# A change to a kernel

A Trainium2 kernel in raw Bass. Each change is traced through the code before it is run; then its result is given, and at the end why.

## The inputs

From the reference program:

~~~python
D_MODEL = 1024
BATCH = 1
SEQ = 2048
DEPTH = 1
DEC_BATCH = 8
DEC_SEQ = 4
PAST_LEN = 16384
PAGE_SIZE = 128
MIX_W = D_MODEL
H_GLA = 4
DV_GLA = MIX_W // 2 // H_GLA
DK_GLA = DV_GLA // 2
GLA_RANK = 16
GLA_TAU = 16.0
H_GDN = 4
DK_GDN = MIX_W // 2 // H_GDN
DV_GDN = DK_GDN
GDN_CONV_W = 4
D_FF = ((8 * D_MODEL // 3) + 127) // 128 * 128
FFN_CONV_W = 3
CHUNK = 32
EPS = 1e-6
GLA_QK = H_GLA * DK_GLA
GLA_V = H_GLA * DV_GLA
GDN_QK = H_GDN * DK_GDN
GDN_V = H_GDN * DV_GDN
GDN_CONV_C = 2 * GDN_QK + GDN_V
IN_SIZES = [GLA_QK, GLA_QK, GLA_V, GLA_V, GLA_RANK, GDN_CONV_C, GDN_V, H_GDN, H_GDN]
N_IN = sum(IN_SIZES)
IN_IDX = list(np.cumsum(IN_SIZES)[:-1].tolist())
kernel_name = "hymba_gla_gdn_convffn_step"
_drawn_inputs = setup_inputs
def setup_inputs(seed: int = 0) -> dict:
    key = jax.random.key(seed)
    ks = jax.random.split(key, 24)
    nrm = jax.random.normal
    f32 = jnp.float32
    dt_min, dt_max = 0.001, 0.1
    dt0 = jnp.exp(jax.random.uniform(ks[13], (DEPTH, H_GDN), f32) * (np.log(dt_max) - np.log(dt_min)) + np.log(dt_min))
    return {
        "x_prompt": nrm(ks[0], (BATCH, SEQ, D_MODEL), f32),
        "x_sample": nrm(ks[1], (DEC_BATCH, DEC_SEQ, D_MODEL), f32),
        "state_gla": 0.3 * nrm(ks[2], (DEPTH, DEC_BATCH, H_GLA, DK_GLA, DV_GLA), f32),
        "state_gdn": 0.1 * nrm(ks[3], (DEPTH, DEC_BATCH, H_GDN, DK_GDN, DV_GDN), f32),
        "state_gdn_conv": nrm(ks[4], (DEPTH, DEC_BATCH, GDN_CONV_W - 1, GDN_CONV_C), f32),
        "state_ffn_conv": nrm(ks[5], (DEPTH, DEC_BATCH, FFN_CONV_W - 1, 2 * D_FF), f32),
        "norm1_g": 1.0 + 0.02 * nrm(ks[6], (DEPTH, D_MODEL), f32),
        "w_in": nrm(ks[7], (DEPTH, D_MODEL, N_IN), f32) * D_MODEL ** -0.5,
        "gla_w_a2": nrm(ks[8], (DEPTH, GLA_RANK, GLA_QK), f32) * GLA_RANK ** -0.5,
        "gla_b_a": 0.1 * nrm(ks[9], (DEPTH, GLA_QK), f32),
        "gla_norm_g": 1.0 + 0.02 * nrm(ks[10], (DEPTH, DV_GLA), f32),
        "gdn_conv_w": nrm(ks[11], (DEPTH, GDN_CONV_W, GDN_CONV_C), f32) * GDN_CONV_W ** -0.5,
        "gdn_a_log": jnp.log(jax.random.uniform(ks[12], (DEPTH, H_GDN), f32, 1.0, 16.0)),
        "gdn_dt_bias": dt0 + jnp.log(-jnp.expm1(-dt0)),
        "gdn_norm_g": 1.0 + 0.02 * nrm(ks[14], (DEPTH, DV_GDN), f32),
        "w_out": nrm(ks[15], (DEPTH, MIX_W, D_MODEL), f32) * MIX_W ** -0.5,
        "norm2_g": 1.0 + 0.02 * nrm(ks[16], (DEPTH, D_MODEL), f32),
        "w_up": nrm(ks[17], (DEPTH, D_MODEL, 2 * D_FF), f32) * D_MODEL ** -0.5,
        "ffn_conv_w": nrm(ks[18], (DEPTH, FFN_CONV_W, 2 * D_FF), f32) * FFN_CONV_W ** -0.5,
        "w_down": nrm(ks[19], (DEPTH, D_FF, D_MODEL), f32) * D_FF ** -0.5,
        "norm_f_g": 1.0 + 0.02 * nrm(ks[20], (D_MODEL,), f32),
    }
def setup_inputs(seed=0):
    import zlib
    import numpy as np
    out = dict(_drawn_inputs(seed))
    spreads = {}
    factors = {'gla_norm_g': 6.229, 'gdn_norm_g': 7.196, 'norm2_g': 2.864, 'norm_f_g': 2.95}
    for name, (base, spread) in spreads.items():
        noise = np.random.default_rng([zlib.crc32(name.encode()), seed]).standard_normal(out[name].shape)
        drawn = base * np.exp(spread * noise) if base else spread * noise
        out[name] = __import__('jax').numpy.asarray(drawn.astype(out[name].dtype))
    for name, factor in factors.items():
        out[name] = (out[name] * factor).astype(out[name].dtype)
    return out
~~~

## The kernel

This version passes the check below. Parts that the changes do not touch are left out, as marked.

~~~python
import math
from contextlib import ExitStack
from functools import partial
from itertools import product as every
import concourse.bass as bass
from concourse import mybir
F32 = mybir.dt.float32
I32 = mybir.dt.int32
ALU = mybir.AluOpType
ACT = mybir.ActivationFunctionType
AX_X = mybir.AxisListType.X
D = 1024
T = 2048
NB, TS = 8, 4
S = NB * TS
C = 128
TILES = T // C
KT = D // C
# ... lines 19 to 22 left out
CT = QKV // C
NIN = 3608
GROUPS = 8
PARTS = 4 * GROUPS
GW = NIN // GROUPS
O_QA, O_VA, O_GA, O_LOW, O_QKV, O_Z, O_BETA, O_DEC = 0, 512, 1024, 1536, 1552, 3088, 3600, 3604
EPS = 1e-6
ABS_BITS = 0x7FFFFFFF
SPANS = [64, 32, 16, 8, 4, 2, 1]
NL = len(SPANS)
SAMPLE_LEVELS = [NL - 2, NL - 1]
E_LAST, E_ZERO = NL, NL + 1
LN_AND_EXP = "natural_log_exp_and_others"
NE = NL + 2
ROUND = 3
ROUNDS = (NL + ROUND) // ROUND
# ... lines 39 to 46 stand in the diff
X_PARTS = ((0, 0, B11), (1, 0, B21), (0, 1, T3), (1, 1, B22))
N0 = 256
def early(arena):
    xb = arena[:, A_X:A_X + 7 * 4 * 528].rearrange("p (b k n) -> p b k n", b=7, k=4)
    wu = arena[:, A_WU:A_WU + 2 * KT * C].rearrange("p (e k c) -> p e k c", e=2, k=KT)
    cwt = arena[:, A_TAPS:A_TAPS + 2 * FT * 19].rearrange("p (c r) -> p c r", r=19)
    return xb, wu, cwt
def sample_states(arena):
    return [arena[:, at:at + n * NB * DV].rearrange("p (h b v) -> p h b v", h=n, b=NB) for at, n in ((0, 2), (4096, H))]
def mixers(nc, arena, s_states_out, x_prompt, x_sample, x_t, state_gla, state_gdn, state_conv, norm1_g, w_in, w_a2, b_a,
           gla_g, conv_w, a_log, dt_bias, gdn_g, w_out, norm2_g, resid, hn_t,
           gla_p, gdn_p, conv_p, conv_s, w_up, ffn_taps):
    with ExitStack() as ctx:
        def sb(name, shape, dt=F32):
            return ctx.enter_context(nc.sbuf_tensor(name, shape, dt))
        bank = [ctx.enter_context(nc.psum_tensor(f"mixer_bank{i}", [C, 512], F32)) for i in range(8)]
        w = arena[:, :].rearrange("p (k n) -> p k n", k=KT)
        ident = sb("ident", [C, C])
# ... lines 65 to 72 left out
        g1 = sb("g1", [C, KT])
        g2 = sb("g2", [C, KT])
# ... lines 75 to 83 left out
        xc = sb("xc", [C, KT, C])
# ... lines 85 to 87 left out
        hs = yo[:, :].rearrange("p (k i) -> p k i", k=KT)
# ... lines 89 to 95 left out
        hnt = sb("hnt", [C, KT, C])
# ... lines 97 to 115 left out
        junk = cx[:, 0:KT, 3:3 + C]
        cv = sb("cv", [C, CT, C])
        th = sb("th", [C, CT, C])
# ... lines 119 to 127 left out
        qe_, ex_, th_ = (v[:].rearrange("p l g i -> p (l g i)") if v is not th else
                         v[:].rearrange("p c i -> p (c i)") for v in (qe, ex, th))
# ... lines 130 to 136 left out
        osq = [cv[:, 8:12, :], kb]
# ... lines 138 to 142 left out
        def after_w(at_, n, *dims):
            v = arena[:, at_:at_ + n]
            names = " ".join("abc"[:len(dims)])
            return v.rearrange(f"p ({names}) -> p {names}", **dict(zip("abc", dims)))
        hs_gla, hs_gdn = sample_states(arena)
# ... lines 148 to 150 left out
        mk_gdn = arena[:, 2048:3072].rearrange("p (b v) -> p b v", b=NB)
        mv_gla = [v.rearrange("p (b v) -> p b v", v=DV) for v in
                  (hnt[0:S, :, :].rearrange("p k i -> p (k i)"), xt[0:S, :], arena[0:S, 3072:4096],
                   arena[0:S, A_MV_GLA:A_MV_GLA + 512],
# ... lines 155 to 162 left out
        xb, wu0, cwt = early(arena)
        taken = []
        def sem(name):
            taken.append(ctx.enter_context(nc.semaphore(name)))
            return taken[-1]
# ... lines 168 to 324 left out
        def level_out(a, l, e, N):
            n = N // 2 if l < NL else N
            c0 = 128 * (a % ROUND) if l < NL else 256
            return bank[5 + 2 * e][0:N, c0:c0 + 2 * (64 if l < NL else 128)]\
# ... lines 329 to 340 left out
        def _(sp):
# ... lines 342 to 345 left out
            for half, loaded in enumerate((s_w_half, s_w_loaded[0])):
                ks = slice(half * KT // 2, (half + 1) * KT // 2)
# ... lines 348 to 369 left out
            def wo_chunk(j, i):
                e, k = divmod(i % 16, KT)
# ... lines 372 to 414 left out
            sp.dma_start(xc[:, :, 0:S], x_columns[:, :, T:T + S]).then_inc(s_xc_loaded, 16)
# ... lines 416 to 434 left out
            for g in range(2):
                for half, part, slot in X_PARTS:
                    c0 = 2 * N0 * g + N0 * part
                    sp.dma_start(xb[:, slot, :, g * N0:(g + 1) * N0],
                                 hn_out[:, half * KT // 2:(half + 1) * KT // 2, c0:c0 + N0])\
# ... lines 440 to 481 left out
            sp.dma_start(resid[T:T + S, :], yo[0:S, :]).then_inc(s_resid_stored, 16)
            sp.wait_ge(s_hs_made, YT)
            sp.dma_start(hn_out[:, :, T:T + S], hs[:, :, 0:S]).then_inc(s_states_out, 16)
# ... lines 485 to 492 left out
        def _(gp):
            gp.memset(ident[:, :], 0.0).then_inc(s_ident_made, 1)
            gp.wait_ge(s_ident_made, 1)
            gp.affine_select(out=ident[:, :], in_=ident[:, :], compare_op=ALU.not_equal, fill=1.0, base=0,
# ... lines 497 to 527 left out
            gp.tensor_tensor(incl_s[:, :], ident[0:S, 0:S], level[0:S, la_, 0:S], ALU.add)\
# ... lines 529 to 569 left out
            def difference(out, a, b):
                for k in range(KT // 2):
# ... lines 572 to 575 left out
            difference(b[T1], b[T3], b[B11]).then_inc(s_early_step, 1)
# ... lines 577 to 584 left out
        def _(pe):
            def project(m, part, N):
# ... lines 587 to 600 left out
                for k in range(quarter * KT // 4, (quarter + 1) * KT // 4):
                    x = pe.matmul(bank[ring(g)][0:N, 0:GW], hnt[:, k, 0:N], w[:, k, g * GW:(g + 1) * GW],
                                  start=(k == 0), stop=(k == KT - 1))
                if quarter == 3:
                    x.then_inc(s_proj_done, 1)
            def project_sample(part):
                m = TILES + 1
                if part >= 2 * KT:
                    return
                r, k = divmod(part, KT)
# ... lines 611 to 613 left out
                if part == KT:
                    pe.wait_ge(s_out_out, 2 * m - 4)
                for g in range(4):
                    c0 = (4 * r + g) * GW
                    x = pe.matmul(bank[1 - r][S * g:S * g + S, 0:GW], hnt[:, k, 0:S], w[:, k, c0:c0 + GW],
                                  start=(k == 0), stop=(k == KT - 1))
                if k == KT - 1:
                    x.then_inc(s_proj_done, 4)
            def project_out(t, part, N, banks_free):
# ... lines 623 to 628 left out
                for k in range(quarter * KT // 4, (quarter + 1) * KT // 4):
                    i = 8 * e + k
                    pe.wait_ge(s_wo_loaded[i % 4], 64 * (t - 1) + 16 * (i // 4 + 1))
                    pe.matmul(bank[e if t == TILES else 0][0:N, :], mixt[k // H][:, k % H, 0:N], wo[i % 4][:, :],
                              start=(k == 0), stop=(k == KT - 1)).then_inc(s_wo_used, 1)
            def project_sample_out(first, last):
                for i in range(first, last):
# ... lines 636 to 642 left out
                    for half in range(2):
                        r = slice(S * (2 * e + half), S * (2 * e + half) + S)
                        x = pe.matmul(bank[0][r, 0:256], mixt[k // H][:, k % H, 0:S],
                                      chunk[:, 256 * half:256 * half + 256], start=(k == 0), stop=(k == KT - 1))
                    x.then_inc(s_wo_used, 1)
            def y_turn(t, N, half):
                if half == 0:
                    pe.wait_ge(s_yn_made, t)
                for k in range(4):
                    c0 = (4 * half + k) * C
                    x = pe.transpose(heads(half)[:, k, 0:N], yn[0:N, c0:c0 + C], ident[0:N, 0:N])
                x.then_inc((s_y_half_turned, s_y_turned)[half], 1)
            def turn_heads(t, N):
# ... lines 656 to 658 left out
                for g in range(4):
                    x = pe.transpose(heads(2)[:, g, 0:N], proj[0:N, g * C:(g + 1) * C], ident[0:N, 0:N])
# ... lines 661 to 663 left out
                pe.transpose(bank[6][0:RANK, 0:N], proj[0:N, O_LOW:O_LOW + RANK], ident[0:N, 0:N])\
                    .then_inc(s_turned, 1)
            def mixer(t, n, sample, fill, turn_y, following):
# ... lines 667 to 671 left out
                for p in range(3):
                    if p == 2:
                        pe.wait_ge(s_mix_out, 2 * t)
                    for g in range(4):
                        c0 = O_QKV + (4 * p + g) * C
                        x = pe.transpose(heads(3 + p)[:, g, 0:N], proj[0:N, c0:c0 + C], ident[0:N, 0:N])
# ... lines 678 to 728 left out
                for p in range(2):
# ... lines 730 to 733 left out
                    else:
                        x = pe.matmul(bank[3 + p][:, :], ones[:, :],
                                      th[:, 4 * p:4 * p + 4, :].rearrange("p h i -> p (h i)"),
# ... lines 737 to 740 left out
                for g in range(2):
                    x = pe.transpose(bank[6][0:N, 256 + g * C:256 + (g + 1) * C], kl[:, g, 0:N], ident[:, :])
                x.then_inc(s_kl_turned, 1)
                pe.wait_ge(s_norm_ln, n)
                for h in range(H):
                    x = pe.transpose(heads(4)[0:N, h, :], cv[:, 8 + h, 0:N], ident[:, :])
# ... lines 747 to 778 left out
                for h in range(H):
                    x = pe.transpose(heads(3)[0:N, h, :], cv[:, 4 + h, 0:N], ident[:, :])
                x.then_inc(s_k_turned, 1)
                for h in range(H):
                    x = pe.matmul(heads(5)[0:N, h, 0:N], cv[:, 4 + h, 0:N], cv[:, 4 + h, 0:N],
                                  start=True, stop=True)
                x.then_inc(s_kk_done, 1)
                for h in range(H):
                    x = pe.matmul(heads(7)[0:N, h, 0:N], cv[:, 4 + h, 0:N], cv[:, h, 0:N],
# ... lines 788 to 798 left out
                def turn_mixed(g):
# ... lines 800 to 802 left out
                    for h in range(H):
                        x = pe.transpose(heads(7 - 2 * g)[:, h, 0:N], osq[g][0:N, h, :], ident[0:N, 0:N])
# ... lines 805 to 815 left out
                for a, l in enumerate(reversed(levels)):
# ... lines 817 to 823 left out
                    for h in range(H):
                        if a:
                            x = block_products(a, l, heads(5)[0:N, h], ltm[0:N, h], xi[0:N, h], 0, N)
                        else:
                            x = pe.transpose(heads(5)[0:N, h, 0:N], ltm[0:N, h, 0:N], ident[0:N, 0:N])
                    x.then_inc(s_p_done, 1)
                    if a == NL - 1:
                        for h in range(H):
                            x = pe.transpose(heads(4)[0:N, h, 0:N], xi[0:N, h, 0:N], ident[0:N, 0:N])
# ... lines 833 to 855 left out
                    for h in range(H):
                        if a:
                            x = block_products(a, l, heads(4)[0:N, h], new[0:N, h], xit[0:N, h], 1, N)
                        else:
                            x = pe.transpose(heads(4)[0:N, h, 0:N], new[0:N, h, 0:N], ident[0:N, 0:N])
# ... lines 861 to 921 left out
                for h in range(H):
# ... lines 923 to 925 left out
                    pe.matmul(heads(3)[0:N, h, :], cv[:, h, 0:N], hgdn[:, h, :], start=True, stop=False)
# ... lines 927 to 957 left out
            for part in range(PARTS):
# ... lines 959 to 964 left out
                if part == 8:
                    pe.wait_ge(s_taps_loaded, 16 * 6)
                    for p in range(3):
                        for g in range(4):
                            x = pe.transpose(heads(5 + p)[:, g, 0:28], taps[p][0:28, g * C:(g + 1) * C],
                                             ident[0:28, 0:28])
# ... lines 971 to 1011 left out
        def _(act):
            act.preload_act_table_set(LN_AND_EXP)
            def front_norm(m, N, steps):
                if 0 in steps:
                    act.wait_ge(s_x_loaded, 16 * m)
                    act.activation(junk[0:N, :, :], xt[0:N, :].rearrange("p (k i) -> p k i", k=KT),
# ... lines 1018 to 1031 left out
            def y_square(t, N):
                act.wait_ge(s_out_out, 2 * t)
                act.activation(junk[0:N, :, :], yo[0:N, :].rearrange("p (k i) -> p k i", k=KT), ACT.Square,
# ... lines 1035 to 1046 left out
            def mixer(t, n, sample, out, fill, front):
# ... lines 1048 to 1051 left out
                act.copy(lowt[:, 0:N], bank[6][0:RANK, 0:N]).then_inc(s_low_out, 1)
# ... lines 1053 to 1055 left out
                for p in range(3):
                    act.wait_ge(s_turned, 5 * t + 3 + p)
                    if sample:
                        for g in range(4):
                            x = act.copy(cx_s[p][:, g, :].rearrange("p (b i) -> p b i", b=NB)[:, :, 3:7],
                                         heads(3 + p)[:, g, 0:S].rearrange("p (b i) -> p b i", b=NB))
                    else:
                        x = act.copy(cx[:, 4 * p:4 * p + 4, 3:3 + C], heads(3 + p))
# ... lines 1064 to 1083 left out
                act.copy(qka[:, 2:4, 0:N], heads(2)[:, 2:4, 0:N]).then_inc(s_qka_out, 1)
                act.wait_ge(s_proj_out, n * GROUPS)
                act.wait_ge(s_o_gated, 2 * t)
                for g, c0 in enumerate((O_GA, O_Z)):
                    act.activation(gate[0:N, g, :, :], proj[0:N, c0:c0 + H * DV]
# ... lines 1089 to 1125 left out
                tq = th_s if sample else th
                act.activation(tq[:, :, 0:N], cv[:, :, 0:N], ACT.Tanh, scale=0.5).then_inc(s_conv_tanh, 1)
                act.wait_ge(s_conv_silu, n)
                act.activation(tq[:, 0:8, 0:N], cv[:, 0:8, 0:N], ACT.Square).then_inc(s_conv_sq, 1)
# ... lines 1130 to 1150 left out
                act.copy(ked[0:N, :], bank[6][0:N, 256:512]).then_inc(s_ked_out, 1)
# ... lines 1152 to 1207 left out
                if sample:
                    for h in range(H):
                        x = act.copy(uu[0:S, h, :], strip(2, h))
                    x.then_inc(s_u_out, 1)
                    act.copy(uu_s, bank[2][:, 0:DV]).then_inc(s_us_out, 1)
                else:
                    act.copy(uu[0:N, :, :], heads(2)[0:N, :, :]).then_inc(s_u_out, 1)
# ... lines 1215 to 1227 left out
            for g in range(GROUPS):
                evacuate(1, g, C)
                if g == 1:
                    for p in range(3):
                        act.wait_ge(s_cw_turned, p + 1)
                        act.copy(cw[:, 4 * p:4 * p + 4, :], heads(5 + p)[:, :, 0:28]).then_inc(s_cw_out, 1)
# ... lines 1234 to 1247 left out
            def last_fill(g):
# ... lines 1249 to 1260 left out
                for i in range(4):
                    r, c0 = slice(S * i, S * i + S), (first + i) * GW
                    act.activation(proj[0:S, c0:c0 + GW], bank[1 - first // 4][r, 0:GW], ACT.Identity,
# ... lines 1264 to 1275 left out
        def _(dve):
            def front_out(m, N):
                dve.wait_ge(s_xc_loaded, 16 * m)
                dve.wait_ge(s_proj_done, GROUPS * (m - 1))
                dve.tensor_tensor(hnt[:, :, 0:N], xc[:, :, 0:N], g1[:, :].unsqueeze(2).to_broadcast([C, KT, N]),
# ... lines 1281 to 1307 left out
            def mixer(t, n, sample, out, front):
# ... lines 1309 to 1320 left out
                def turn_levels(first, last):
                    for a, l in list(enumerate(levels + [NL]))[first:last]:
# ... lines 1323 to 1325 left out
                        for e in range(2):
# ... lines 1327 to 1332 left out
                            else:
                                msk = ident[0:N, 0:N].bitcast(I32).unsqueeze(1)
                                x = dve.copy_predicated(out, msk.to_broadcast([N, 2, N]), new)
                        x.then_inc(s_at_level, 1)
                def conv_tap(tap):
                    if tap:
                        dve.wait_ge(s_tap, 4 * t + tap)
                    for c in range(CT):
                        if sample:
                            src = cx_s[c // 4][:, c % 4, :].rearrange("p (b i) -> p b i", b=NB)[:, :, tap:tap + TS]
                            dst = cv[:, c, 0:S].rearrange("p (b i) -> p b i", b=NB)
                        else:
                            src, dst = cx[:, c, tap:tap + C], cv[:, c, :]
# ... lines 1346 to 1426 left out
                for g, c0 in enumerate((O_GA, O_Z)):
                    dve.wait_ge(s_gates_tanh, 3 * t + g + 1)
                    dve.scalar_tensor_tensor(out=gate[0:N, g, :, :].rearrange("p h v -> p (h v)"),
                                             in0=gate[0:N, g, :, :].rearrange("p h v -> p (h v)"), scalar=1.0,
                                             in1=proj[0:N, c0:c0 + H * DV], op0=ALU.add, op1=ALU.mult)\
# ... lines 1432 to 1442 left out
                tq = th_s if sample else th
                dve.wait_ge(s_conv_tanh, n)
                for p in range(3):
                    x = dve.scalar_tensor_tensor(out=cv[:, 4 * p:4 * p + 4, 0:N],
                                                 in0=tq[:, 4 * p:4 * p + 4, 0:N], scalar=1.0,
                                                 in1=cv[:, 4 * p:4 * p + 4, 0:N], op0=ALU.add, op1=ALU.mult)
# ... lines 1449 to 1475 left out
                for p in range(2):
                    x = dve.tensor_tensor(cv[:, 4 * p:4 * p + 4, 0:N], cv[:, 4 * p:4 * p + 4, 0:N],
# ... lines 1478 to 1509 left out
                dve.tensor_tensor(cv[:, 0:4, 0:N], cv[:, 0:4, 0:N], egrow[:, :, 0:N], ALU.mult)\
# ... lines 1511 to 1540 left out
                unit = ident[0:N, 0:N].unsqueeze(1).to_broadcast([N, H, N])
                for a, l in enumerate(reversed(levels)):
# ... lines 1543 to 1551 left out
                    product = packed(heads(5)[0:N, :, 0:N // 2], l) if a else blocks(heads(5)[0:N, :, 0:N], l, 0)
                    dve.tensor_tensor(blocks(new, l, 0), product,
# ... lines 1554 to 1599 left out
                if sample:
                    dve.wait_ge(s_qg_made, n)
                    for h in range(H):
                        x = dve.tensor_tensor(mq_gdn[:, h, :, :], cols_s[:, :, :],
                                              cv[:, h, 0:S].unsqueeze(1).to_broadcast([C, NB, S]), ALU.mult)
# ... lines 1605 to 1682 left out
            dve.wait_ge(s_hn_out, TILES + 1)
            for p in range(3):
                x = dve.tensor_copy(cx_s[p].rearrange("p c (b i) -> p c b i", b=NB)[:, :, :, 0:3],
                                    cw[:, 4 * p:4 * p + 4, 4:28].rearrange("p c (b i) -> p c b i", b=NB))
            x.then_inc(s_sample_halo, 1)
            mixer(TILES - 1, TILES, False, True, lambda: None)
            mixer(TILES, TILES + 1, True, True, lambda: None)
    return range(taken[0].num, taken[-1].num + 1)
def mlp(nc, arena, s_states_out, w_up, w_down, norm_f_g, resid, hn_t, y_p, y_s, ffn_p, ffn_s,
        gla_s, gdn_s):
# ... lines 1693 to 1699 stand in the diff
        CLOSING = (16, 18)
        Q0 = (0, OUTS[0] * (PAIRS - 1) + CLOSING[0])
        ORDER = (0, 1, 4, 5, 2, 6, 3, 7)
        PW = T // 2 + S
        HK = KT // 2
        S1, S2, S3, S4 = range(4)
        bank = [ctx.enter_context(nc.psum_tensor(f"mlp_bank{i}", [C, 512], F32)) for i in range(8)]
        run_bank, p_bank, q_bank = bank[0:2], bank[2], bank[3]
        acc = sb("acc", [C, 7, 4, 512])
        y_sample = (arena[0:S, 8320:8832], arena[0:S, 7808:8320])
        act_ = [arena[:, i * PW:(i + 1) * PW] for i in range(4)]
        act_sums = arena[:, 4224:5760].rearrange("p (i n) -> p i n", i=3)
        wd_sums = arena[:, 5760:7808].rearrange("p (i n) -> p i n", i=4)
# ... lines 1713 to 1719 stand in the diff
        wd_last = [wu[1][:, i, :, :].rearrange("p k n -> p (k n)") for i in range(2)]
        ws = [sb(f"ws{i}", [C, 4, HK, C]) for i in range(2)]
        raw = [[sb(f"raw{i}{e}", [C, 2 + PW]) for e in range(2)] for i in range(2)]
# ... lines 1723 to 1730 stand in the diff
        f_ss, f_ln, f_rs = (sb(x, [C, YT]) for x in ("f_ss", "f_ln", "f_rs"))
        f_half = [sb(f"f_half{e}", [C, 1]) for e in range(2)]
        eps = sb("eps_mlp", [C, 1])
        def sem(name):
            return ctx.enter_context(nc.semaphore(name))
        def y_tile(t):
            return acc[:, 1 + t // 4 * 2:3 + t // 4 * 2, t % 4, :]
        def half_acc(t, e, N):
            return y_sample[e] if t == 8 else acc[0:N, 1 + t // 4 * 2 + e, t % 4, :]
        def first_out(ps, i):
            return Q0[ps] + OUTS[ps] * i
        s_ident_made = sem("ident_made")
        s_fold_made = sem("fold_made")
        s_parts_cleared = sem("parts_cleared")
        s_acc_loaded = sem("acc_loaded")
        s_acc_step = sem("acc_step")
        s_acc_ready = sem("acc_ready")
# ... lines 1748 to 1754 stand in the diff
        s_x1_made = sem("x1_made")
        s_wu_loaded = [sem("wu_loaded0"), sem("wu_loaded1")]
        s_ws_step = sem("ws_step")
        s_ws_made = sem("ws_made")
        s_first_step = sem("first_step")
        s_first_made = sem("first_made")
        s_wd_loaded = sem("wd_loaded")
        s_gf_loaded = sem("gf_loaded")
        s_last_loaded = sem("last_loaded")
        s_m1, s_m2, s_m3, s_m4, s_m5, s_m6, s_m7 = (sem(f"product{i}") for i in range(1, 8))
        s_m1_out = sem("m1_out")
        s_u2_out = sem("u2_out")
        s_u3_out = sem("u3_out")
        s_c21_out = sem("c21_out")
# ... lines 1769 to 1794 left out
        def group(ps, f, j):
            return J0[ps] + PASSES[ps][1] * f + j
        def fixed(f, k):
            return isinstance(f, int) and f < k
        def two_before(ps, f):
            if fixed(f, 2):
                return 0 if ps == 0 else 2 * (FT - 1 + f)
            return J0[ps] + PASSES[ps][1] * (f - 1)
        def sums(engine, p, s_step, step, s_made):
            a11, a12 = wu[p][:, 0, 0:HK, :], wu[p][:, 0, HK:KT, :]
            a21, a22 = wu[p][:, 1, 0:HK, :], wu[p][:, 1, HK:KT, :]
# ... lines 1806 to 1813 left out
        def _(sp):
            def x_blocks(ps):
                t0, G, N, _, _ = PASSES[ps]
                src = hn_t.rearrange("(k p) n -> p k n", p=C)
                sp.wait_ge(s_m3, J0[ps])
                for g in range(G):
                    for half, part, slot in X_PARTS:
                        c0 = t0 + 2 * N * g + N * part
                        sp.dma_start(xb[:, slot, :, g * N:(g + 1) * N],
                                     src[:, half * HK:(half + 1) * HK, c0:c0 + N]).then_inc(s_x_in[g], 16)
            def up(ps, f, p):
                if two_before(ps, f) is not 0:
                    sp.wait_ge(s_m3, two_before(ps, f))
                for e in range(2):
                    sp.dma_start(wu[p][:, e, :, :], w_up.rearrange("(k p) n -> p k n", p=C)
                                 [:, :, bass.ds(e * DFF + f * C, C)]).then_inc(s_wu_loaded[p], 16)
# ... lines 1830 to 1834 left out
            def start(ps):
# ... lines 1836 to 1838 left out
                for b in range(4):
                    rows = slice(ps * T // 2 + b // 2 * 512, ps * T // 2 + b // 2 * 512 + 512)
# ... lines 1841 to 1843 left out
                if ps:
                    for e in range(2):
                        sp.dma_start(y_parts[64 * e:64 * e + S, :], resid[T:T + S, e * 512:e * 512 + 512])\
                            .then_inc(s_acc_loaded, 16)
            def loop(ps):
                up(ps, 3, 1)
                with sp.Fori(2, PAIRS) as i:
                    up(ps, sp.snap(2 * i), 0)
                    up(ps, sp.snap(2 * i + 1), 1)
                    down(ps, sp.snap(i - 1))
                if ps == 0:
                    up(1, 0, 0)
# ... lines 1856 to 1863 left out
            def stores(ps, first, last):
                for k, t in list(enumerate(ORDER))[first:last]:
                    sp.wait_ge(s_f_out, 8 * ps + k + 1)
                    r0 = ps * T // 2 + t * C
                    sp.dma_start(y_p[r0:r0 + C, :].rearrange("p (e d) -> p e d", e=2), y_tile(t)).then_inc(s_y_stored, 16)
            up(0, 1, 1)
            hs_gla, hs_gdn = sample_states(arena)
# ... lines 1871 to 1877 left out
            up(0, 2, 0)
# ... lines 1879 to 1882 left out
            up(1, 1, 1)
            up(1, 2, 0)
# ... lines 1885 to 1903 left out
        def _(pe):
            def product(out, left, slot, ps, g, first):
                N = PASSES[ps][2]
                for k in range(HK):
                    x = pe.matmul(out[:, 0:N], left[:, k, :], xb[:, slot, k, g * N:(g + 1) * N],
                                  start=first and k == 0, stop=k == HK - 1,
                                  skip_group_check=not first)
                return x
            def m1(ps, f, p, g):
                J = group(ps, f, g)
                if not (fixed(f, 1) and ps == 0):
                    pe.wait_ge(s_c21_out, J - 1)
                if fixed(f, 1) and ps:
                    pe.wait_ge(s_x_in[g], 64)
                product(run_bank[(p * ps + g) % 2], wu[p][:, 0, 0:HK, :], B11, ps, g, True).then_inc(s_m1, 1)
            def up(ps, f, p, fill):
                G = PASSES[ps][1]
                if not (fixed(f, 1) and ps == 0):
                    pe.wait_ge(s_wu_loaded[p], 16 * (f + p) + 16 * FT * ps)
                a12, a22 = wu[p][:, 0, HK:KT, :], wu[p][:, 1, HK:KT, :]
                for g in range(G):
                    J = group(ps, f, g)
                    run = run_bank[(p * ps + g) % 2]
                    if g == 0:
                        m1(ps, f, p, g)
                    if not (fixed(f, 1) and ps == 0 and g == 0):
                        pe.wait_ge(s_p_added, J)
                    product(p_bank, a12, B21, ps, g, True).then_inc(s_m2, 1)
                    if fixed(f, 1) and ps:
                        pe.wait_ge(s_xt_made, g + 1)
                    elif fixed(f, 1) and g == 1:
                        pe.wait_ge(s_x1_made, 1)
                    if g == 0 and fixed(f, 1) and ps == 0:
                        pe.wait_ge(s_first_made, 1)
                    elif g == 0:
                        pe.wait_ge(s_ws_made, FT * ps + f)
                    pe.wait_ge(s_m1_out, J + 1)
                    product(run, ws[p][:, S2, :, :], T2, ps, g, False).then_inc(s_m6, 1)
                    if not (fixed(f, 1) and ps == 0 and g == 0):
                        pe.wait_ge(s_q2_added, J)
                    product(q_bank, ws[p][:, S1, :, :], T1, ps, g, True).then_inc(s_m5, 1)
                    pe.wait_ge(s_u2_out, J + 1)
                    product(run, ws[p][:, S3, :, :], T3, ps, g, False).then_inc(s_m7, 1)
                    if g + 1 < G:
                        m1(ps, f, p, g + 1)
                    else:
                        fill()
                    pe.wait_ge(s_u3_out, J + 1)
                    product(run, a22, T4, ps, g, False).then_inc(s_m4, 1)
                    pe.wait_ge(s_q1_added, J + 1)
                    product(q_bank, ws[p][:, S4, :, :], B22, ps, g, False).then_inc(s_m3, 1)
# ... lines 1955 to 1962 left out
            def down(ps, i, p, half, first, last):
                a0, a1 = act_[2 * p], act_[2 * p + 1]
                if first == 0 and half == 0:
                    pe.wait_ge(s_act_made, group(ps, 2 * i + 1, PASSES[ps][1]))
# ... lines 1967 to 1978 left out
                if ps and half and last >= 14:
                    bank_free(ps, i, 28)
                    for e in range(2):
                        for j in range(2):
                            r = slice(64 * e + S * j, 64 * e + S * j + S)
                            x = pe.matmul(bank[4][r, :], act_[2 * p + j][:, T // 2:T // 2 + S],
# ... lines 1985 to 1993 left out
            def turn_tails(r):
# ... lines 1995 to 1999 left out
                for c in range(6):
                    x = pe.transpose(bank[r % 2 * 2 + c // 4][0:2 * FT, c % 4 * C:c % 4 * C + C], tails[:, 6 * r + c, :],
                                     ident[:, :])
                x.then_inc(s_tails_turned, 1)
            def close(ps):
# ... lines 2005 to 2007 left out
                for k, t in enumerate(ORDER + (8,) * ps):
                    if k == 2:
                        pe.wait_ge(s_act_made, group(ps, FT - 1, PASSES[ps][1]))
# ... lines 2011 to 2019 left out
            def pair(ps, i, p):
                up(ps, 2 * i if isinstance(i, int) else pe.snap(2 * i), 0, lambda: down(ps, i - 1, 1 - p, 0, 0, 2))
                down(ps, i - 1, 1 - p, 0, 2, 14)
                up(ps, 2 * i + 1 if isinstance(i, int) else pe.snap(2 * i + 1), 1,
                   lambda: down(ps, i - 1, 1 - p, 1, 0, 2))
                down(ps, i - 1, 1 - p, 1, 2, 14)
            for ps in range(2):
                up(ps, 0, 0, lambda: None)
                up(ps, 1, 1, lambda: None)
                pair(ps, 1, 1)
                for i in range(2, PAIRS - 1):
                    pair(ps, i, i % 2)
                pair(ps, PAIRS - 1, 0)
                close(ps)
        @block.scalar
        def _(act):
            def m1_out(ps, f, p, g):
                N = PASSES[ps][2]
                c0 = 2 + 2 * N * g
                J = group(ps, f, g)
                if g == 0 and two_before(ps, f) is not 0:
                    act.wait_ge(s_act_made, two_before(ps, f))
                    act.wait_ge(s_tails_kept, FT * ps + f - 1)
                act.wait_ge(s_m1, J + 1)
                act.copy(raw[p][0][:, c0:c0 + N], run_bank[(p * ps + g) % 2][:, 0:N]).then_inc(s_m1_out, 1)
            def first_taps(ps, f, p, g):
                _, G, N, _, _ = PASSES[ps]
                J = group(ps, f, g)
                c0 = 2 * N * g
                sample = ps == 1 and g == G - 1
                n = 2 * N - S if sample else 2 * N
                if g == 0:
                    act.wait_ge(s_cf_made, 2 * (FT * ps + f + 1))
                if not (fixed(f, 1) and ps == 0 and g == 0):
                    act.wait_ge(s_act_made, J)
                act.wait_ge(s_q1_added, J + 1)
                act.wait_ge(s_c21_out, J + 1)
                for e in (1, 0):
                    if e == 0:
                        act.wait_ge(s_q2_added, J + 1)
                    act.activation(cv[e][:, 0:n], raw[p][e][:, c0:c0 + n], ACT.Identity, scale=cf[p][:, e, 0:1])\
                        .then_inc(s_first_taps, 1)
                if sample:
                    act.wait_ge(s_raws_made, f + 1)
                    for e in range(2):
                        act.activation(cv[e][:, n:n + S].rearrange("p (b i) -> p b i", b=NB), raws[p][e][:, :, 0:TS],
                                       ACT.Identity, scale=cf[p][:, e, 0:1]).then_inc(s_first_taps, 1)
            def tanh(ps, f, g):
                n = 2 * PASSES[ps][2]
                J = group(ps, f, g)
                act.wait_ge(s_mtap, 4 * J + 2)
                if not (fixed(f, 1) and ps == 0 and g == 0):
                    act.wait_ge(s_act_made, J)
                act.activation(th[:, 0:n], cv[0][:, 0:n], ACT.Tanh, scale=0.5).then_inc(s_mtanh, 1)
            def up(ps, f, p):
                _, G, N, _, _ = PASSES[ps]
                for g in range(G):
                    J = group(ps, f, g)
                    run = run_bank[(p * ps + g) % 2]
                    c0 = 2 + 2 * N * g
                    if g == 0:
                        m1_out(ps, f, p, 0)
                        if not fixed(f, 1):
                            tanh(ps, f - 1, G - 1)
                    act.wait_ge(s_m6, J + 1)
                    act.copy(raw[p][0][:, c0 + N:c0 + 2 * N], run[:, 0:N]).then_inc(s_u2_out, 1)
                    act.wait_ge(s_m7, J + 1)
                    act.copy(raw[p][1][:, c0 + N:c0 + 2 * N], run[:, 0:N]).then_inc(s_u3_out, 1)
                    if g + 1 < G:
                        m1_out(ps, f, p, g + 1)
                    act.wait_ge(s_m4, J + 1)
                    act.copy(raw[p][1][:, c0:c0 + N], run[:, 0:N]).then_inc(s_c21_out, 1)
                    first_taps(ps, f, p, g)
                    if g + 1 < G:
                        tanh(ps, f, g)
            for ps in range(2):
                up(ps, 0, 0)
                up(ps, 1, 1)
                for f in range(2, FT):
                    up(ps, f, f % 2)
                tanh(ps, FT - 1, PASSES[ps][1] - 1)
                act.preload_act_table_set(LN_AND_EXP)
                act.wait_ge(s_tails_kept, FT * ps + FT - 1)
                for k, t in enumerate(ORDER + (8,) * ps):
# ... lines 2104 to 2106 left out
                    if t == 8:
                        for e in range(2):
                            x = act.activation(raw[0][e][0:N, 2:514], y_sample[e], ACT.Square,
                                               accum_out=f_half[e][0:N, :])
                    else:
                        x = act.activation(raw[0][1][0:N, 2:2 + D].rearrange("p (e d) -> p e d", e=2),
# ... lines 2113 to 2122 left out
                    if ps and k in (2, 4, 6):
                        r = k // 2 - 1
                        act.wait_ge(s_tails_turned, r + 1)
                        for b in range(2):
                            n = 4 - 2 * b
                            x = act.copy(tailt[:, 6 * r + 4 * b:6 * r + 4 * b + n, :],
# ... lines 2129 to 2131 left out
        def _(gp):
            def difference(out, a, b):
                for k in range(HK):
                    x = gp.tensor_tensor(out[:, k, :], a[:, k, :], b[:, k, :], ALU.subtract)
                return x
            def x_sums(ps):
                _, G, N, _, _ = PASSES[ps]
                gp.wait_ge(s_act_made, J0[ps])
                for g in range(G):
# ... lines 2141 to 2144 left out
                    gp.wait_ge(s_x_in[g], 64)
                    difference(b[T1], b[T3], b[B11]).then_inc(s_xt_step, 1)
# ... lines 2147 to 2151 left out
            def first_x_sums():
                b = [xb[:, i, :, N0:2 * N0] for i in range(7)]
                gp.tensor_tensor(b[T1], b[T3], b[B11], ALU.subtract).then_inc(s_x1_step, 1)
# ... lines 2155 to 2164 left out
            def taps(ps, f, p):
# ... lines 2166 to 2174 left out
                for e in range(2):
                    if ps:
                        gp.tensor_copy(raw[p][e][:, 0:2].unsqueeze(1), halo[:, e, bass.ds(f, 1), :])
                    x = gp.tensor_copy(raws[p][e][:, :, 0:2], cf[p][:, e, 3:19].rearrange("p (b r) -> p b r", b=NB))
                x.then_inc(s_cf_made, 1)
            def keep(ps, f, p):
                G = PASSES[ps][1]
# ... lines 2182 to 2185 left out
                if ps == 0:
                    for e in range(2):
                        x = gp.tensor_copy(halo[:, e, bass.ds(f, 1), :], raw[p][e][:, T // 2:T // 2 + 2].unsqueeze(1))
                    x.then_inc(s_tails_kept, 1)
                    return
                for e in range(2):
                    x = gp.tensor_copy(raws[p][e][:, :, 2:2 + TS],
                                       raw[p][e][:, 2 + T // 2:2 + PW].rearrange("p (b i) -> p b i", b=NB))
# ... lines 2194 to 2196 left out
                for e in range(2):
                    c = slice(e * FT, e * FT + FT)
                    gp.tensor_copy(tails[:, 0:2, c][:, :, bass.ds(f, 1)], raw[p][e][:, T // 2:T // 2 + 2].unsqueeze(2))
# ... lines 2200 to 2224 left out
            gp.memset(ident[:, :], 0.0).then_inc(s_ident_made, 1)
            gp.wait_ge(s_ident_made, 1)
            gp.affine_select(out=ident[:, :], in_=ident[:, :], compare_op=ALU.not_equal, fill=1.0, base=0,
# ... lines 2228 to 2230 left out
            halves = ident[:, :].rearrange("p (e j i) -> p e j i", e=2, j=2)
# ... lines 2232 to 2247 left out
        def _(dve):
            def add(ps, f, p, g, between=(), behind=()):
                N = PASSES[ps][2]
                J = group(ps, f, g)
                c0 = 2 + 2 * N * g
                dve.wait_ge(s_m2, J + 1)
                dve.wait_ge(s_m1_out, J + 1)
                v = raw[p][0][:, c0:c0 + N]
# ... lines 2256 to 2260 left out
                v = raw[p][1][:, c0 + N:c0 + 2 * N]
# ... lines 2262 to 2266 left out
                v = raw[p][0][:, c0 + N:c0 + 2 * N]
                dve.tensor_tensor(v, v, q_bank[:, 0:N], ALU.add).then_inc(s_q2_added, 1)
            def act_parts(ps, i, p):
# ... lines 2270 to 2272 left out
                dve.wait_ge(s_act_made, group(ps, 2 * i + 1, PASSES[ps][1]))
# ... lines 2274 to 2294 left out
            def conv(ps, f, p, g, a, i):
                _, G, N, _, _ = PASSES[ps]
                J = group(ps, f, g)
                c0 = 2 * N * g
# ... lines 2299 to 2306 left out
                for e in range(2):
                    if e:
                        dve.wait_ge(s_c21_out, J + 1)
                    for tap in (1, 2):
# ... lines 2311 to 2313 left out
                        parts = [(cv[e][:, 0:n], raw[p][e][:, c0 + tap:c0 + tap + n])]
                        if sample:
                            parts.append((cv[e][:, n:n + S].rearrange("p (b i) -> p b i", b=NB),
# ... lines 2317 to 2322 left out
                dve.scalar_tensor_tensor(out=cv[0][:, 0:2 * N], in0=th[:, 0:2 * N], scalar=1.0,
                                         in1=cv[0][:, 0:2 * N], op0=ALU.add, op1=ALU.mult).then_inc(s_msilu, 1)
# ... lines 2325 to 2330 left out
                dve.scalar_tensor_tensor(out=act_[a][:, c0:c0 + 2 * N], in0=cv[0][:, 0:2 * N], scalar=0.5,
                                         in1=cv[1][:, 0:2 * N], op0=ALU.mult, op1=ALU.mult)\
                    .then_inc(s_act_made, 1)
            def up(ps, i, p, e, parts=()):
                f = 2 * i + e if isinstance(i, int) else dve.snap(2 * i + e)
                G = PASSES[ps][1]
                for g in range(G):
                    add(ps, f, e, g, *(parts[g] if g < len(parts) else ()))
                    if g + 1 < G:
                        conv(ps, f, e, g, 2 * p + e, i)
                return lambda: conv(ps, f, e, G - 1, 2 * p + e, i)
# ... lines 2342 to 2347 left out
                    if o % 14 == 0 and not (fixed(i, 1) and ps == 0 and o == 0):
                        dve.wait_ge(s_y_added, n + o)
                    dve.tensor_tensor(v, v, bank[4 + o % 4][:, :], ALU.add).then_inc(s_y_added, 1)
            def combine(ps, n, q0, q1, steps):
                v = [None] + [acc[:, m, q0:q1, :] for m in range(7)]
                n += 21 * ps
                for k in steps:
                    to, by, done = ((6, 1, 0), (2, 1, 0), (7, 6, 1), (6, 5, 3), (3, 6, 4), (4, 7, 3), (5, 7, 4))[k]
                    if k == 0:
                        dve.wait_ge(s_y_added, first_out(ps, PAIRS - 2) + 14 * (q0 // 2 + 1))
                    if done:
# ... lines 2359 to 2365 stand in the diff
                N = S if t == 8 else C
                K = 8 * ps + k
                dve.wait_ge(s_f_rsed, K + 1)
                dve.wait_ge(s_gf_loaded, 16 * (ps + 1))
                if t == 8:
                    for e in range(2):
                        x = dve.scalar_tensor_tensor(out=y_sample[e], in0=y_sample[e], scalar=f_rs[0:N, K:K + 1],
                                                     in1=gf[0:N, e, :], op0=ALU.mult, op1=ALU.mult)
                else:
                    x = dve.scalar_tensor_tensor(out=y_tile(t), in0=y_tile(t), scalar=f_rs[:, K:K + 1], in1=gf,
                                                 op0=ALU.mult, op1=ALU.mult)
# ... lines 2377 to 2403 left out
            def finish_parts(ks):
                parts = [(partial(finish, 0, k, ORDER[k]),) for k in ks]
                return [parts[2 * g:2 * g + 2] for g in range(len(parts) // 2)]
            def pair(ps, i, p):
                act_part, (first, second) = (partial(act_parts, ps, i - 1, 1 - p),), weight_parts(ps, i - 1)
                last = up(ps, i, p, 0, (((), act_part), (first, second)))
# ... lines 2410 to 2413 left out
                closing = fixed(i, PAIRS) and i == PAIRS - 1
                last = up(ps, i, p, 1, combine_parts(ps) if closing else ())
                down(ps, i - 1, 1)
                last()
            sums(dve, 0, s_first_step, 0, s_first_made)
            dve.memset(eps[:, :], EPS)
            dve.memset(f_ss[:, :], 1.0)
            for i in range(2):
                for e in range(2):
                    x = dve.memset(raw[i][e][:, 0:2], 0.0)
# ... lines 2424 to 2431 stand in the diff
                pair(ps, PAIRS - 1, 0)
                close(ps)
def hybrid_layer(nc, x_prompt, x_sample, x_t, state_gla, state_gdn, state_gdn_conv,
                 norm1_g, w_in, gla_w_a2, gla_b_a, gla_norm_g, gdn_conv_w, gdn_a_log, gdn_dt_bias,
                 gdn_norm_g, w_out, norm2_g, w_up, ffn_taps, w_down, norm_f_g,
                 y_p, y_s, gla_p, gdn_p, conv_p, ffn_p, gla_s, gdn_s, conv_s, ffn_s):
    resid = nc.dram_tensor("resid", (T + S, D), F32, kind="Internal").ap()
    hn_t = nc.dram_tensor("hn_t", (D, T + S), F32, kind="Internal").ap()
    xp, xs = x_prompt[0], x_sample.rearrange("b t d -> (b t) d")
    with nc.sbuf_tensor("arena", [C, KT * NIN], F32) as arena, nc.semaphore("states_out") as s_states_out:
        spent = mixers(nc, arena, s_states_out, xp, xs, x_t,
# ... lines 2443 to 2452 left out
        mlp(nc, arena, s_states_out, w_up[0], w_down[0], norm_f_g,
# ... lines 2454 to 2459 left out
_OUTS = [(1, T, D), (NB, TS, D), (1, 1, H, DKA, DV), (1, 1, H, DV, DV), (1, 1, 3, QKV),
         (1, 1, 2, 2 * DFF), (1, NB, H, DKA, DV), (1, NB, H, DV, DV), (1, NB, 3, QKV),
         (1, NB, 2, 2 * DFF)]
def kernel(**inputs):
# ... lines 2464 to 2470 left out
    laid = dict(inputs, ffn_taps=rows.reshape(19, 2 * FT, C).transpose(2, 1, 0),
                x_t=_np.concatenate([inputs["x_prompt"][0], inputs["x_sample"].reshape(S, D)]).T)
# ... lines 2473 to 2482 left out
~~~

## The check

Each version is built for the chip and then run in the instruction-level simulator with its race detector on. The run must end, and the outputs must be finite and agree with the reference within bounds. A version can fail by a data race, a semaphore race, a deadlock, NaN or inf, wrong values, a read of memory that it has not written, or a refusal by the build. The simulator fills memory that was never written with NaN and refuses most reads of bytes that still belong to an earlier tile.

## Change 1, to the kernel above

~~~diff
--- before.py
+++ after.py
@@ -39,8 +39,7 @@
 DFF = 2816
 FT = DFF // C
 ALL = T + S
-UB = 5
-UW = ALL // UB
+UW = T // 4 + S // 2
 YT = TILES + 1
 A_MQ_GLA, A_MV_GLA, A_TAPS, A_WU, A_X = 9216, 10240, 10752, 11588, 14080
 B11, B21, B22, T1, T2, T3, T4 = range(7)
@@ -1693,7 +1692,7 @@
     with ExitStack() as ctx:
         def sb(name, shape, dt=F32):
             return ctx.enter_context(nc.sbuf_tensor(name, shape, dt))
-        PASSES = ((0, 2, 256, 0, 8), (T // 2, 3, 176, 8, 9))
+        PASSES = ((0, 2, 256, 0, 8), (T // 2, 2, 264, 8, 9))
         J0 = (0, 2 * FT)
         PAIRS = FT // 2
         OUTS = (28, 29)
@@ -1713,7 +1712,7 @@
         wd = [arena[:, 8320 + i * D:8320 + (i + 1) * D] for i in range(2)]
         gf = act_sums[:, 0:2, :]
         xb, wu0, cwt = early(arena)
-        ident = sb("ident_mlp", [C, C])
+        ident = arena[:, A_WU + 2 * KT * C:A_WU + 2 * KT * C + C]
         y_parts = sb("y_parts", [C, 512])
         fold = arena[:, 10368:10368 + 2 * S].rearrange("p (e i) -> p e i", e=2)
         wu = [wu0, sb("wu1", [C, 2, KT, C])]
@@ -1723,8 +1722,8 @@
         raws = [[sb(f"raws{i}{e}", [C, NB, 2 + TS]) for e in range(2)] for i in range(2)]
         halo = sb("halo", [C, 2, FT, 2])
         cf = [sb(f"cf{i}", [C, 2, 19]) for i in range(2)]
-        cv = [sb(f"mcv{e}", [C, 512]) for e in range(2)]
-        th = sb("mth", [C, 512])
+        cv = [sb(f"mcv{e}", [C, UW]) for e in range(2)]
+        th = sb("mth", [C, UW])
         tails = sb("tails", [C, 2 + 2 * NB, 2 * FT])
         tailt = xb[:, :, :, :].rearrange("p b k n -> p (b k n)")[0:2 * FT, 0:(2 + 2 * NB) * C]\
             .rearrange("p (r c) -> p r c", c=C)
@@ -1748,7 +1747,7 @@
         s_combined = sem("combined")
         s_sums_step = sem("sums_step")
         s_down_sums = sem("down_sums")
-        s_x_in = [sem(f"x_in_group{g}") for g in range(3)]
+        s_x_in = [sem(f"x_in_group{g}") for g in range(2)]
         s_xt_made = sem("xt_made")
         s_xt_step = sem("xt_step")
         s_x1_step = sem("x1_step")
@@ -2359,7 +2358,7 @@
                         dve.wait_ge(s_combined, n + done)
                     dve.tensor_tensor(v[to], v[to], v[by], ALU.add).then_inc(s_combined, 1)
             def combine_parts(ps):
-                cuts = ((0, 1, 3, 5, 7), (0, 1, 2, 3, 4, 5, 7))[ps]
+                cuts = (0, 1, 3, 5, 7)
                 parts = [(partial(combine, ps, 0, 0, 2, range(a, b)),) for a, b in zip(cuts, cuts[1:])]
                 return [(parts[2 * g], parts[2 * g + 1]) for g in range(PASSES[ps][1])]
             def finish(ps, k, t):
@@ -2424,8 +2423,8 @@
             x.then_inc(s_zeros_made, 1)
             dve.wait_ge(s_zeros_made, 1)
             for ps in range(2):
-                up(ps, 0, 0, 0, finish_parts(range(0, 6)) if ps else ())()
-                up(ps, 0, 0, 1, finish_parts(range(6, 8)) if ps else ())()
+                up(ps, 0, 0, 0, finish_parts(range(0, 4)) if ps else ())()
+                up(ps, 0, 0, 1, finish_parts(range(4, 8)) if ps else ())()
                 pair(ps, 1, 1)
                 for i in range(2, PAIRS - 1):
                     pair(ps, i, i % 2)
~~~

### Trace

1. The hunks, in order.
 - Constants: `UB` goes; `UW` changes from 2080 // 5 = 416 to 512 + 16 = 528.
 - `PASSES[1]`: three groups of N = 176 become two of N = 264. This alters `group()`, every `for g in range(G)`, the `xb` columns, the matmul widths and the order in which run banks are used.
 - `ident` of the second phase: from its own tensor to arena columns from `A_WU + 2 * KT * C`.
 - `cv`, `th`: 512 columns to `UW`.
 - `s_x_in`: three semaphores to two.
 - `combine_parts`: one set of cuts for both passes.
 - `finish_parts`: 0..3 and 4..7 instead of 0..5 and 6..7.

2. Does any printed line still use `UB`? None does. Its uses, if any, would be in left-out lines, so nothing is concluded from it.

3. Do the widths fit? 2 × 2 × 264 = 1056 = `PW` = 1024 + 32.
 - The load's `c0 = t0 + 2 * N * g + N * part` gives 1024, 1288, 1552 and 1816; the last ends at 2080 = T + S.
 - `xb` has 528 columns and `g * N:(g + 1) * N` ends at 528.
 - A product writes 264 fp32 of a 512-column bank, so it stays in one bank.
 - `raw` has 2 + 1056 columns. The last group's c0 = 2 + 528, and c0 + 2N = 1058, which is exactly the end.
 - `cv[e][:, 0:n]` takes n = 528 for g = 0, and n = 496 plus 32 sample columns for g = 1. Both fit in 528; the old 512 would not have held them.
 - `act_` is written up to 528 + 528 = 1056.

4. Is the new `ident` on bytes of something live? A_WU = 11588, plus 2 × 8 × 128 = 2048, gives 13636; ident occupies 13636 to 13764.
 - `xb` starts at 14080. The taps end at 10752 + 836 = 11588, and `wu0` ends at 13636.
 - The down weights end at 10368, and `fold` at 10432.
 - `tailt` is laid over `xb`, not over this gap.
 - So no printed view of the second phase meets it. It is written by `gp.memset(ident[:, :], 0.0)` and then `affine_select`, under the same name, before the use in `halves`.
 - Views of the first phase in left-out lines cannot be checked. As an operand it starts on a 4-byte element and takes its partitions from dim 0, so it is legal for TensorE and GpSimd.

5. Space: three tensors grow by 16 columns, 192 bytes per partition, and a 512-byte tensor goes. The total falls.

6. Semaphores per group: with G = 2, `s_x_in[g]` is indexed 0 and 1. Four loads of 16 give 64, matching `wait_ge(s_x_in[g], 64)`. Group numbers of pass 1 run from 44 to 44 + 2 × 22 = 88. `two_before(1, f)` for f = 0 is 2 × 21 = 42; for f = 2 it is 44 + 2 × 1 = 46, the count after tile f = 0. The terms counted within pass 1 scale with `PASSES`.

7. The closing lists: cuts (0, 1, 3, 5, 7) give four parts, and `range(PASSES[ps][1])` = 2 takes indices 0 to 3. All seven steps are present. `finish_parts(range(0, 4))` gives two entries of two, and `range(4, 8)` two more; `up` consumes `parts[g]` for g = 0 and 1. With the old six-element range a third entry would have been dropped, so the halves match the new G.

8. Run banks. PE, ACT and the group's later products all use `run_bank[(p * ps + g) % 2]`. How does this alternate over successive groups?
 - Pass 0: p * ps = 0, so the banks are 0, 1, 0, 1, always alternating.
 - Pass 1 before the change, G = 3: even f gives 0, 1, 0; odd f gives 1, 0, 1; the next even f starts at 0. Always alternating.
 - Pass 1 now, G = 2: f = 0 (p = 0) gives 0, 1; f = 1 (p = 1) gives 1, 0; f = 2 (p = 0) gives 0, 1; f = 3 gives 1, 0.
 - So the last group of each tile and the first group of the next tile share a bank.

9. Does a wait protect the shared bank? Take f = 1, g = 0 of pass 1: J = 44 + 2 = 46, bank (1 + 0) % 2 = 1. The preceding group, 45 (f = 0, g = 1), used bank (0 + 1) % 2 = 1.
 - The new group's first product is preceded by `pe.wait_ge(s_c21_out, J - 1)`, that is, 45. Value 45 is reached when group 44's copy is done.
 - Group 45's copy, `act.copy(raw[p][1][:, c0:c0 + N], run[:, 0:N]).then_inc(s_c21_out, 1)`, raises it to 46, which PE does not await.
 - The wait is one group loose and is sound only while neighbouring groups use different banks.

10. Could some other PE wait imply that copy?
 - After group 45's `m4` product PE executes `pe.wait_ge(s_q1_added, J + 1)`, the `m3` product, then in the next `up` the wait on `s_wu_loaded[p]` and `m1`.
 - `s_wu_loaded` comes from SP loads whose printed gate is `s_m3`, a PE semaphore.
 - `s_q1_added` is a VectorE add into the `c0 + N` half of `raw[p][1]`; the c21 copy fills the other half. Lines 2262 to 2266 are left out, but ACT's own order places group 45's c21 copy after `s_m4`, and `conv` issues its own `dve.wait_ge(s_c21_out, J + 1)` after the adds, so `add` gives no sign of waiting for it. DVE's earlier convs imply only older groups.
 - For f = 0 to f = 1 the code is `up(ps, 0, 0, lambda: None)` then `up(ps, 1, 1, ...)`, with no down products between. Later tiles have `down(..., 2, 14)` between, whose bank waits concern `s_y_added` of earlier work. VectorE calls `down(ps, i - 1, 1)` before `last()`, so those adds do not imply the last conv's c21 wait either.

11. What are the two accesses? ACT reads bank 1, columns 0 to 263, of group 45's result; PE writes the same columns in `product(..., B11, ps, g, True)`, whose first matmul has start set. The PSUM page of the Trainium skill says that the engines run unarbitrated, and that a TensorE write with a ScalarE read in one bank and quadrant must be guarded by a semaphore. The four `m3` matmuls usually give ACT time, so values may survive, but time is not an order. The unordered pair recurs at f = 2 (bank 0, groups 47 and 48) and at every tile boundary of pass 1.

12. Does this also hang? The semaphore counts are unchanged in form and every wait has its increments, so no cycle appears. Inside a tile the pair g = 0, g = 1 still alternates, so `m1` of g = 1, issued before `m4` of g = 0, is not in conflict.

13. Weighing: shapes, space, counts and the closing parts all agree. The bank selection does not: two groups per tile with `p * ps` in the index make neighbours share a bank under a wait meant for two banks. The pair is unordered on every schedule, first at group 46. The forecast is a data race on PSUM; wrong values would need PE's write to come before ACT's copy is done. What remains uncertain is only an order hidden in the left-out lines of `add`.

Verdict before the run: it fails with a data race (chance of passing: 6 in 100).

### Result

The version failed with a data race.

~~~text
PsumBankConflict: PSUM bank conflict (core 0): Activation READ(mlp_bank1) and the earlier PE WRITE(mlp_bank1) both use PSUM bank 1, partitions 0-31, and nothing orders them: the earlier instruction is PE instruction #10183 and engine Activation is only synchronized with PE instructions through #10175.
Prior Instruction I-21659 :  PE Matmult out=[dt.float32@mlp_bank1_set:[[512, 128], [1, 264]]] in=[dt.float32@arena_set+15664:[[28864, 128], [1, 264]], dt.float32@wu1_set+384:[[2048, 128], [1, 128]]] start_tensor_calc=False stop_tensor_calc=True tile_size=(128, 128) tile_position=(0, 0)  update:S[product1]++1
Current Instruction I-24775 : ACT TensorCopy wait:S[product4]>=46 out=[dt.float32@raw01_set+530:[[1058, 128], [1, 264]]] in=[dt.float32@mlp_bank1_set:[[512, 128], [1, 264]]]  update:S[c21_out]++1
~~~

## Trying a fix

Steps 8 to 11 found it. The earlier PE instruction, updating product1, is group 46's m1 (wu1, k = 3); ACT's copy waiting product4>=46 is group 45's. Both use mlp_bank1. The index can again alternate. Waiting for J inside m1 would deadlock, since m1(g + 1) precedes m4.

~~~diff
--- before.py
+++ after.py
@@ -1915,5 +1915,5 @@
                 if fixed(f, 1) and ps:
                     pe.wait_ge(s_x_in[g], 64)
-                product(run_bank[(p * ps + g) % 2], wu[p][:, 0, 0:HK, :], B11, ps, g, True).then_inc(s_m1, 1)
+                product(run_bank[g], wu[p][:, 0, 0:HK, :], B11, ps, g, True).then_inc(s_m1, 1)
             def up(ps, f, p, fill):
                 G = PASSES[ps][1]
@@ -1923,5 +1923,5 @@
                 for g in range(G):
                     J = group(ps, f, g)
-                    run = run_bank[(p * ps + g) % 2]
+                    run = run_bank[g]
                     if g == 0:
                         m1(ps, f, p, g)
@@ -2041,5 +2041,5 @@
                     act.wait_ge(s_tails_kept, FT * ps + f - 1)
                 act.wait_ge(s_m1, J + 1)
-                act.copy(raw[p][0][:, c0:c0 + N], run_bank[(p * ps + g) % 2][:, 0:N]).then_inc(s_m1_out, 1)
+                act.copy(raw[p][0][:, c0:c0 + N], run_bank[g][:, 0:N]).then_inc(s_m1_out, 1)
             def first_taps(ps, f, p, g):
                 _, G, N, _, _ = PASSES[ps]
@@ -2075,5 +2075,5 @@
                 for g in range(G):
                     J = group(ps, f, g)
-                    run = run_bank[(p * ps + g) % 2]
+                    run = run_bank[g]
                     c0 = 2 + 2 * N * g
                     if g == 0:
~~~

Both passes now have two groups, so run_bank[g] alternates within tiles, across tiles and from pass 0 to pass 1. The existing wait for J - 1 then covers group J - 2, the last user of the same bank. PE and ACT change together, and no count or space changes. The remaining risk is a fault hidden so far, in left-out lines about the moved ident or the closing of pass 1; it looks modest. Chance of passing: 88 in 100.

The patched version passed the check.

The run confirms that `run_bank[g]` in all four printed places, two on PE and two on ACT, removes the unordered pair; the patched version was not run on a chip. It cures the fault, adds no wait and keeps the whole change. It gives up only generality: with three groups `run_bank[2]` would be outside the two banks. The pass also shows no fault from the moved `ident` or the closing parts in this check.

## Why change 1 failed

The rule, from the message and the PSUM page of the Trainium skill: two engines on one bank and quadrant need an order. The wait for `J - 1` reaches back two groups, so it protects a bank only if neighbouring groups use different ones. Before the change, three groups with the `p * ps` shift always alternated. The page says that an overlap on a chip raises PSUM_COLLISION and can return wrong data; whether this one overlaps was not run.

The trace in hindsight. The forecast was right. Steps 8 and 9 decided it. Recounted, two details need correction, and neither changes the verdict. Step 6 runs the group numbers of pass 1 to 88, but the last group is 87 and 88 is the count after it. Step 10 says that later tiles have `down(..., 2, 14)` between, but `pair(ps, 1, 1)` begins with the `up` of tile 2, so tiles 1 and 2 have no down products between them either. The result settles the doubt left in step 13, "an order hidden in the left-out lines of `add`": the checker found none. Step 10 leaned on unprinted lines for those adds and for the down products' bank waits. Step 11's "usually give ACT time" is a guess, and in the printed message PE's write is the earlier access. Steps 2 and 4 left `UB` and first-phase uses open; the patched version keeps those edits, so they do no harm in this check.

To carry over. When a change alters the number of groups per tile, list the bank of each group across tile boundaries and compare it with how many groups back the reuse wait reaches.
